# A change to a kernel

A Trainium2 kernel in Tile for eight cores. Each change is traced through the code before it is run; then its result is given, and at the end why.

## The inputs

From the reference program:

~~~python
D_MODEL = 1024
BATCH = 1
SEQ = 512
DEPTH = 2
MLA_HEADS = 8
MLA_Q_LORA = 256
MLA_KV_LORA = 128
MLA_NOPE = 64
MLA_ROPE = 32
MLA_V = 64
MLA_WIDTH = MLA_HEADS * MLA_V
DIFF_HEADS = 4
DIFF_HEAD_DIM = 64
DIFF_WIDTH = DIFF_HEADS * 2 * DIFF_HEAD_DIM
DIFF_ROT = DIFF_HEAD_DIM // 4
ROPE_THETA = 500000.0
Q_BLOCK = 128
DEEPNORM_ALPHA = (2 * DEPTH) ** 0.25
DEEPNORM_BETA = (8 * DEPTH) ** -0.25
LN_EPS = 1e-5
RMS_EPS = 1e-6
IN_SPLITS = (MLA_Q_LORA, MLA_KV_LORA, MLA_ROPE, MLA_WIDTH,
             DIFF_WIDTH, DIFF_WIDTH, DIFF_WIDTH, DIFF_WIDTH, 2 * D_MODEL)
IN_COLS = sum(IN_SPLITS)
kernel_name = "hybrid_mla_diffattn_gated_deepnorm"
_drawn_inputs = setup_float32
def setup_float32(seed: int = 0) -> dict:
    key = jax.random.key(0)
    ks = jax.random.split(key, 16)
    f32 = jnp.float32
    def nrm(k, shape, scale):
        return jax.random.normal(k, shape, f32) * scale
    return {
        "x": jax.random.normal(ks[0], (BATCH, SEQ, D_MODEL), f32),
        "w_in": nrm(ks[1], (DEPTH, D_MODEL, IN_COLS), D_MODEL ** -0.5),
        "g_q": 1.0 + nrm(ks[2], (DEPTH, MLA_Q_LORA), 0.02),
        "w_q_up": nrm(ks[3], (DEPTH, MLA_Q_LORA, MLA_HEADS * (MLA_NOPE + MLA_ROPE)), MLA_Q_LORA ** -0.5),
        "g_kv": 1.0 + nrm(ks[4], (DEPTH, MLA_KV_LORA), 0.02),
        "w_kv_up": nrm(ks[5], (DEPTH, MLA_KV_LORA, MLA_HEADS * (MLA_NOPE + MLA_V)), MLA_KV_LORA ** -0.5),
        "diff_lambda": nrm(ks[6], (DEPTH, 4, DIFF_HEAD_DIM), 0.1),
        "g_diff": 1.0 + nrm(ks[7], (DEPTH, 2 * DIFF_HEAD_DIM), 0.02),
        "w_branch_a": nrm(ks[8], (DEPTH, MLA_WIDTH, D_MODEL), MLA_WIDTH ** -0.5),
        "w_branch_b": nrm(ks[9], (DEPTH, DIFF_WIDTH, D_MODEL), DIFF_WIDTH ** -0.5),
        "b_merge": nrm(ks[10], (DEPTH, 2 * D_MODEL), 0.02),
        "w_out": nrm(ks[11], (DEPTH, D_MODEL, D_MODEL), D_MODEL ** -0.5 * DEEPNORM_BETA),
        "ln_gamma": 1.0 + nrm(ks[12], (DEPTH, D_MODEL), 0.02),
        "ln_beta": nrm(ks[13], (DEPTH, D_MODEL), 0.02),
    }
def setup_float32(seed=0):
    import zlib
    import numpy as np
    out = dict(_drawn_inputs(seed))
    spreads = {}
    factors = {'g_q': 8.0,
     'w_q_up': 3.677,
     'g_kv': 8.0,
     'w_kv_up': 3.32,
     'diff_lambda': 3.052,
     'g_diff': 8.0,
     'w_branch_a': 3.306,
     'b_merge': 8.0}
    for name, (base, spread) in spreads.items():
        noise = np.random.default_rng([zlib.crc32(name.encode()), seed]).standard_normal(out[name].shape)
        drawn = base * np.exp(spread * noise) if base else spread * noise
        out[name] = __import__('jax').numpy.asarray(drawn.astype(out[name].dtype))
    for name, factor in factors.items():
        out[name] = (out[name] * factor).astype(out[name].dtype)
    return out
def setup_inputs():
    return {k: jnp.asarray(v).astype(jnp.bfloat16) for k, v in setup_float32(0).items()}
~~~

## The kernel

This version passes the check below. Parts that the changes do not touch are left out, as marked.

~~~python
import math
import numpy as np
from concourse import mybir
import concourse.bass as bass
from concourse.replica_groups import PhysicalAddress, get_dma_mask_from_physical, logical_to_physical_core_id
BF = mybir.dt.bfloat16
HF = mybir.dt.float16
F32 = mybir.dt.float32
AF = mybir.ActivationFunctionType
ALU = mybir.AluOpType
AX = mybir.AxisListType
ROPE_THETA = 500000.0
ALPHA = 4 ** 0.25
G8 = [list(range(8))]
def input_shard_spec():
    c8 = ("core_a", "core_b", "hbm")
    return {
        "w_q_up": (None, None, c8),
        "w_kv_up": (None, None, c8),
    }
def _angles(half):
    inv = ROPE_THETA ** (-np.arange(half, dtype=np.float32) / np.float32(half))
    return np.arange(512, dtype=np.float32)[:, None] * inv.astype(np.float32)[None, :]
# ... lines 24 to 49 left out
def place(ops, tiles, pools):
    LAT = {True: 0.08, False: 0.2}
# ... lines 52 to 57 left out
    def tail(n):
        if n not in rank:
            rank[n] = by[n][2] + by[n][8] + max([tail(m) + LAT[by[m][1] == by[n][1]] for m in succ[n]], default=0.0)
        return rank[n]
# ... lines 62 to 97 left out
def kernel(tc, ins, outs):
# ... lines 99 to 111 left out
    with tc.sbuf_pool(name="const", bufs=1) as cp, \
# ... lines 113 to 116 left out
            tc.tile_pool(name="ps_s", bufs=4, space=bass.MemoryType.PSUM) as ps_s, \
            tc.tile_pool(name="ps_t", bufs=2, space=bass.MemoryType.PSUM) as ps_t, \
            tc.tile_pool(name="ps_a", bufs=2, space=bass.MemoryType.PSUM) as ps_a:
        def pS():
            return ps_s.tile([128, 512], F32, name="pS", tag="s")
        def pA():
            return ps_a.tile([128, 512], F32, name="pA", tag="a")
        def pT(dt=HF):
            return ps_t.tile([128, 1024], dt, name="pT", tag="t")
# ... lines 126 to 128 left out
        def ld(out, in_):
            if hold[0]:
                held.append((out, in_))
                return
            i = nc.sync.dma_start(out=out, in_=in_)
            if gate[0] is not None:
                tc.add_manual_dep(i.ins, gate[0].ins.name, mybir.DependencyInfo(mybir.DependencyClass.Sync, mybir.DependencyReason.DATA), reason="load order")
        xall = cp.tile([128, 4, 1024], BF, name="xall")
        idb = cp.tile([128, 128], BF, name="idb")
        wc = wp.tile([128, 8, 512], BF, name="wc")
        nc.gpsimd.memset(wc[:, :, 416:512], 0.0)
        def load_c(l):
            for j in range(2):
                ld(out=wc[:, 4 * j:4 * j + 4, 0:416], in_=w_in[l, j * 512:(j + 1) * 512, 0:416].rearrange("(k p) c -> p k c", p=128))
        def load_mla(l):
            w = wp.tile([128, 2, 96], BF, name=f"wqraw{l}")
            ld(out=w[:], in_=ins["w_q_up"][l, :, :].rearrange("(k p) c -> p k c", p=128))
            wkv = wp.tile([128, 128], BF, name=f"wkv{l}")
            ld(out=wkv[:], in_=ins["w_kv_up"][l, :, :])
            return w, wkv
        wqs = [wp.tile([128, 2, 128], BF, name=f"wq{l}") for l in range(2)]
        def prep_mla(l, after=None):
            w, wq = mraw[l][0], wqs[l]
            m_ = [nc.gpsimd.tensor_copy(out=wq[:, :, 0:96], in_=w[:]),
                  nc.gpsimd.tensor_scalar_mul(out=wq[:, :, 96:112], in0=w[:, :, 80:96], scalar1=-1.0),
                  nc.gpsimd.tensor_copy(out=wq[:, :, 112:128], in_=w[:, :, 64:80])]
            if after is not None:
                for i in m_:
                    tc.add_manual_dep(i.ins, after.ins.name, mybir.DependencyInfo(mybir.DependencyClass.NoSync, mybir.DependencyReason.SCHED_ONLY), reason="order")
        bases = (928, 1440, 1952, 2464)
        def load_d(l, j):
            w = wp.tile([128, 8, 128], BF, name=f"wd{j}", tag=f"wd{j}")
            ld(out=w[:], in_=w_in[l, :, bass.ds(hd * 128 + bases[j], 128)].rearrange("(k p) c -> p k c", p=128))
            return w
        def load_ga(l):
            wga = wp.tile([128, 8, 64], BF, name="wga", tag="wga")
            ld(out=wga[:], in_=w_in[l, :, bass.ds(pid * 64 + 416, 64)].rearrange("(k p) c -> p k c", p=128))
            return wga
        def load_gates(l):
            wg = wp.tile([128, 8, 256], BF, name="wg", tag="wg")
            for j in range(2):
                ld(out=wg[:, 4 * j:4 * j + 4, :], in_=w_in[l, j * 512:(j + 1) * 512, bass.ds(pid * 256 + 2976, 256)].rearrange("(k p) c -> p k c", p=128))
            return wg
        def load_branches(l):
            wbb = wp.tile([128, 4, 1024], BF, name="wbb", tag="wbb")
            for j in range(2):
                ld(out=wbb[:, 2 * j:2 * j + 2, :], in_=ins["w_branch_b"][l, j * 256:(j + 1) * 256, :].rearrange("(h v) c -> v h c", v=128))
            wba = wp.tile([128, 4, 1024], BF, name="wba", tag="wba")
            for j in range(2):
                ld(out=wba[:, 2 * j:2 * j + 2, :], in_=ins["w_branch_a"][l, j * 256:(j + 1) * 256, :].rearrange("(h v) c -> v h c", v=128))
            return wba, wbb
        def load_out(l):
            wo = wp2.tile([128, 8, 1024], BF, name="wo", tag="wo")
            for j in range(4):
                ld(out=wo[:, 2 * j:2 * j + 2, :], in_=ins["w_out"][l, j * 256:(j + 1) * 256, :].rearrange("(k p) c -> p k c", p=128))
            return wo
        load_c(0)
        cs = cp.tile([128, 2, 512], HF, name="cs")
        nc.gpsimd.memset(cs[:, 0, :], 1.0)
        nc.gpsimd.memset(cs[:, 1, :], 0.0)
        ld(out=idb[:], in_=idb_d[:, :])
        xo = cp.tile([128, 512], BF, name="xo")
        ld(out=xo[:], in_=ins["x"][0, bass.ds(pid * 64, 64), :].rearrange("t (h c) -> (t h) c", h=2))
        krt = cp.tile([128, 64], F32, name="krt")
        gqk = cp.tile([128, 2, 256], BF, name="gqk")
        nc.gpsimd.memset(gqk[64:128, :, 128:256], 0.0)
        for t in range(4):
            ld(out=xall[:, t, :], in_=ins["x"][0, t * 128:(t + 1) * 128, :])
            if t == 1:
                ld(out=krt[64:128, :], in_=kr_d[bass.ds(pid * 64, 64), :])
            if t == 2:
                ld(out=gqk[0:64, :, :].rearrange("p l c -> p (l c)"), in_=ins["g_q"][:, :].rearrange("l c -> (l c)").partition_broadcast(64))
        ld(out=gqk[64:128, :, 0:128], in_=ins["g_kv"][:, :].rearrange("l c -> (l c)").partition_broadcast(64).rearrange("p (l c) -> p l c", l=2))
        hmat = cp.tile([128, 4, 128], HF, name="hmat")
        ld(out=hmat[:], in_=hm_d[:, :, :])
# ... lines 204 to 210 left out
        tm = cp.tile([128, 512], F32, name="tm")
        nc.gpsimd.memset(tm[0:64, :], 1.0 / math.sqrt(96.0))
        ld(out=tm[64:128, :], in_=tm_d[:, :])
        hold[0] = True
# ... lines 215 to 217 left out
        dl = cp.tile([128, 2, 4, 64], BF, name="dl")
        ld(out=dl[:], in_=ins["diff_lambda"][:, :, :].rearrange("l a d -> (l a d)").partition_broadcast(128))
        gdr = cp.tile([128, 2, 128], BF, name="gdr")
        ld(out=gdr[:], in_=ins["g_diff"][:, :].rearrange("l d -> (l d)").partition_broadcast(128))
        bmr = cp.tile([128, 2, 2], BF, name="bmr")
# ... lines 223 to 227 left out
        pmat = cp.tile([128, 2, 128], HF, name="pmat")
        ld(out=pmat[:], in_=pm_d[:, :, :])
        pair = cp.tile([128, 128], F32, name="pair")
        ld(out=pair[:], in_=pair_d[:, :])
        lng = cp.tile([128, 2, 2, 512], BF, name="lng")
        wo = load_out(0)
        hold[0] = False
        def release(after):
            gate[0] = after
            for o, i in held:
                ld(out=o, in_=i)
            gate[0] = None
        negh = cp.tile([128, 2], F32, name="negh")
        nc.gpsimd.memset(negh[:], -0.5)
        ybs = [cp.tile([128, 8, 64], HF, name=f"ybs{l}") for l in range(2)]
        for l in range(2):
            nc.gpsimd.memset(ybs[l][:], 0.0)
        yhl = [cp.tile([128, 2, 64], HF, name=f"yhl{t}") for t in range(4)]
        for t in range(4):
            nc.gpsimd.memset(yhl[t][:], 0.0)
        wz = cp.tile([128, 512], BF, name="wz")
        nc.vector.memset(wz[:], 0.0)
        og = [cp.tile([128, 8, 256], BF, name=f"og{b}") for b in range(2)]
        for b in range(2):
            nc.vector.memset(og[b][:], 0.0)
        def warm(T, n, w=512):
            for _ in range(n):
                nc.tensor.matmul(T[:, 0:w], lhsT=wz[:, 0:128], rhs=wz[:, 0:w], start=True, stop=True)
        order = tc.manual_schedule(engines={mybir.EngineType.PE, mybir.EngineType.DVE, mybir.EngineType.Activation})
        order.__enter__()
        pid_t = nc.tensor.partition_id()
        pid_v = nc.vector.partition_id()
        par_s = nc.scalar.partition_id() % 2
        par_v = pid_v % 2
        par_t = pid_t % 2
        C = pA()
        warm(C, 10, 256)
        nc.vector.memset(C[0:64, 256:257], 16e-3)
        xTo0 = cp.tile([128, 8, 64], BF, name="xTo0")
        tp_ = pT(BF)
        for j in range(4):
            nc.tensor.transpose(tp_[:, j * 128:(j + 1) * 128], xo[:, j * 128:(j + 1) * 128], idb[:])
        nc.vector.tensor_copy(out=xTo0[:].rearrange("p (k h) f -> p k h f", h=2), in_=tp_[:, 0:512].rearrange("p (k f h) -> p k h f", k=4, h=2))
        xT = cp.tile([128, 8, 512], BF, name="xT0", tag="xTbig")
        def x_tr(T, t):
            for k in range(8):
                nc.tensor.transpose(T[:, k * 128:(k + 1) * 128], xall[:, t, k * 128:(k + 1) * 128], idb[:])
        def x_ev(T, t):
            iv = T[:].rearrange("p (k f) -> p k f", k=8)
            (nc.scalar.copy if t == 3 else nc.vector.tensor_copy)(out=xT[:, :, t * 128:(t + 1) * 128], in_=iv)
        def xt_tile():
            return ps_s.tile([128, 1024], BF, name="xt", tag="s")
        warm(C, 3, 256)
        xt0 = xt_tile()
        x_tr(xt0, 0)
        x_ev(xt0, 0)
        warm(C, 1, 256)
        def c_mm(C, lhs, wc, KO, i0, n):
            i = i0
            for k in range(8):
                for h in range(2):
                    nc.tensor.matmul(C[h * 64:(h + 1) * 64, 0:256], lhsT=lhs(k), rhs=wc[:, KO[k], h * 256:(h + 1) * 256], start=i == 0, stop=i == n - 1)
                i += 1
        colls, blocks, arrive = {}, {}, []
        def enter(key, outs_, n):
            blocks[key] = tc.collective(replica_groups=G8, shared_outs=[o[:] for o in outs_], sems=n, stream=key)
            colls[key] = blocks[key].__enter__()
        def close(key):
            blocks[key].__exit__(None, None, None)
        def a2a(dst, src, i):
            cc = colls["y"]
            inc = cc.remote_dma_broadcast_einops(dst, src, remote_sem=cc.sems[i], rearrange="R P S F -> S P R F")
            arrive.append((i, inc, dst))
        KT = [(k % 2) * 4 + k // 2 for k in range(8)]
        KO = list(range(8))
        c_mm(C, lambda k: xTo0[:, k, :], wc, KT, 0, 8)
        bmh = cp.tile([128, 2, 2], F32, name="bmh")
        kvc = cp.tile([128, 129], F32, name="kvc")
        nc.vector.memset(kvc[64:128, 128:129], math.sqrt(128e-6))
        ob = [cp.tile([128, 129], F32, name=f"ob{u}") for u in range(2)]
        for u in range(2):
            nc.vector.memset(ob[u][:, 128:129], math.sqrt(128e-5))
        gds = cp.tile([128, 2, 128], F32, name="gds")
        lam_init = [0.8 - 0.6 * math.exp(-0.3 * i) for i in range(2)]
        lpr = cp.tile([128, 2, 2, 64], F32, name="lpr")
        dlv = dl[:].rearrange("p l (a b) d -> p l a b d", b=2)
        nlam = cp.tile([128, 2], F32, name="nlam")
        lsum = cp.tile([128, 4], F32, name="lsum")
        lexp = cp.tile([128, 4], F32, name="lexp")
        late, khi = {}, []
        vd_last = [None]
        def load_ln(l):
            for i, nm in enumerate(("ln_gamma", "ln_beta")):
                for h in range(2):
                    ld(out=lng[h * 64:(h + 1) * 64, l, i, :], in_=ins[nm][l, h * 512:(h + 1) * 512].partition_broadcast(64))
        def late_loads(after):
            gate[0] = after
            late["wba"], late["wbb"] = load_branches(1)
            late["wo"] = load_out(1)
            gate[0] = None
        for l in range(2):
            last = l == 1
            nv = 1 if last else 2
            junk = sp.tile([128, 384], BF, name="junk")
            junkd = sp.tile([128, 129], BF, name="junkd")
            wq_d, wk_d, wv_d, wgb = wd
            wkv = mraw[l][1]
            def X(k, a=0, n=512):
                return xT[:, k, a:a + n] if l == 0 else xT[k // 4][:, k % 4, a:a + n]
            def xq(k, a=0, n=256):
                return (xT[:, k, :] if l == 0 else xT[k // 4][:, k % 4, :])[:, bass.ds(par_t * 256 + a, n)]
            ops = []
            def op(name, eng, dur, deps, fn, rel=0.0, alloc=None, uses=(), lat=0.0):
                ops.append((name, eng, dur, tuple(deps), fn, rel, alloc, tuple(uses), lat))
            PS = {}
            PM = 0.263
            YP = 128
            GD = HF if last else F32
            R = dict(q=7.2, kdb=0.0, qd=4.0, vd=9.0, ga=9.8, gb=11.3, gm=13.0) if l == 0 else dict(q=0.0, kdb=1.5, qd=0.0, vd=2.0, ga=2.0, gb=2.0, gm=2.0)
            qk = sp.tile([128, 768], HF, name="qk")
            qkc = sp.tile([128, 768], HF, name="qkc")
            qks = sp.tile([128, 768], HF, name="qks")
            qkr = sp.tile([128, 768], HF, name="qkr")
            ds = [sp.tile([128, 2], F32, name=f"ds{u}") for u in range(2)]
            rs = [sp.tile([128, 1], F32, name=f"rs{t}") for t in range(4)]
            rr = [sp.tile([128, 1], F32, name=f"rr{t}") for t in range(4)]
            gts = [sp.tile([128, 8, 64], GD, name=f"gts{l}{j}") for j in range(2)]
            gtg = [sp.tile([128, 8, 64], GD, name=f"gtg{l}{j}") for j in range(2)]
            o2 = [sp.tile([128, 128], F32, name=f"o2{u}") for u in range(2)]
            dr = [sp.tile([128, 2], F32, name=f"dr{u}") for u in range(2)]
            obm = [sp.tile([128, 1], F32, name=f"obm{u}") for u in range(2)]
            obr = [sp.tile([128, 1], F32, name=f"obr{u}") for u in range(2)]
            yb = [sp.tile([128, 128], HF, name=f"yb{u}") for u in range(2)]
            gsab = sp.tile([128, 512], F32, name="gsab")
            th = sp.tile([128, 512], F32, name="th")
            VD = sp.tile([128, 4, 128], HF, name="VD")
            V = sp.tile([128, 2, 256], HF, name="V")
            kh = sp.tile([128, 512], HF, name="kh")
            qh = sp.tile([128, 512], HF, name="qh")
            kl = sp.tile([128, 512], HF, name="kl")
            qf = sp.tile([128, 512], F32, name="qf")
            ql = sp.tile([128, 512], HF, name="ql")
            yas = sp.tile([YP, 8, 64], HF, name=f"yas{l}")
            yag = cp.tile([YP, 8, 64], HF, name=f"yag{l}")
            ybg = cp.tile([128, 8, 64], HF, name="ybg", tag="ybg")
            cg = sp.tile([128, 2, 2, 2, 512], HF, name="cg")
            mm_ = nc.tensor.matmul
            qs = bass.ds(par_v * 256, 256)
            ms = [sp.tile([128, 1], F32, name="ms")]
            rstd = sp.tile([128, 1], F32, name="rstd")
            ra = sp.tile([128, 32], F32, name="ra")
            rb = sp.tile([128, 32], F32, name="rb")
            cl = sp.tile([128, 256], F32, name="cl")
            chl = sp.tile([128, 2, 256], HF, name="chl")
            csend = sp.tile([128, 4 * nv, 64], HF, name=f"csend{l}")
            op("csq", "A", 0.45, [], lambda: nc.scalar.activation(out=junk[0:64, 0:257], in_=C[0:64, 0:257], func=AF.Square, scale=1.0 / 16.0, accum_out=ms[0][0:64, :]))
            def f():
                nc.vector.tensor_copy(out=kvc[64:128, 0:128], in_=C[64:128, 0:128])
                nc.vector.scalar_tensor_tensor(out=junkd[64:128, :], in0=kvc[64:128, :], scalar=1.0 / 128.0, in1=kvc[64:128, :], op0=ALU.mult, op1=ALU.mult, accum_out=ms[0][64:128, :])
            op("ckq", "D", 0.4, [], f)
            pw = []
            op("crs", "G", 0.55, ["csq", "ckq"], lambda: pw.append(nc.gpsimd.tensor_tensor(out=rstd[:], in0=ms[0][:], in1=negh[:, 0:1], op=ALU.pow)))
            def f():
                nc.vector.tensor_mul(out=ra[64:128, :], in0=C[64:128, 128:160], in1=krt[64:128, 0:32])
                nc.vector.tensor_mul(out=rb[64:128, 0:16], in0=C[64:128, 144:160], in1=krt[64:128, 32:48])
                nc.vector.tensor_mul(out=rb[64:128, 16:32], in0=C[64:128, 128:144], in1=krt[64:128, 48:64])
                for c in (192, 224):
                    nc.vector.tensor_add(out=cl[64:128, c:c + 32], in0=ra[64:128, :], in1=rb[64:128, :])
            op("ckr", "D", 0.6, ["ckq"], f)
            def f():
                nc.vector.scalar_tensor_tensor(out=cl[:, 0:192], in0=C[:, 0:192], scalar=rstd[:], in1=gqk[:, l, 0:192], op0=ALU.mult, op1=ALU.mult)
                nc.vector.scalar_tensor_tensor(out=cl[0:64, 192:256], in0=C[0:64, 192:256], scalar=rstd[0:64, :], in1=gqk[0:64, l, 192:256], op0=ALU.mult, op1=ALU.mult)
                nc.vector.tensor_copy(out=chl[:, 0, :], in_=cl[:])
                if not last:
                    nc.vector.tensor_sub(out=chl[:, 1, :], in0=cl[:], in1=chl[:, 0, :])
            op("ccl", "D", 1.15, ["crs", "ckr"], f)
            def f():
                for s in range(nv):
                    for j in range(2):
                        o = (s * 2 + j) * 128
                        nc.tensor.transpose(PS["ct"][:, o:o + 128], chl[:, s, j * 128:(j + 1) * 128], idh)
            op("ctr", "P", 0.3, ["ccl"], f, alloc=("t", "ct"), uses=["ct"])
            def f():
                cs_i = nc.scalar.copy(out=csend[:], in_=PS["ct"][:, 0:256 * nv].rearrange("p (k f) -> p k f", k=4 * nv))
                cc = colls["c"]
                inc = cc.remote_dma_broadcast_einops(cg[:, 0:nv].rearrange("p s j g (r f) -> p (s j g) r f", r=8), csend[:], remote_sem=cc.sems[0], repeat="R p k f -> S p k R f")
                cc.wait_inc(cc.sems[0], inc, acquire=[cg[:, 0:nv]])
                close("c")
                enter("y", [yag, ybg] + gtg, 4)
                if l == 0:
                    release(cs_i)
                else:
                    gate[0] = cs_i
                    late["wg"] = load_gates(1)
                    gate[0] = None
            op("cg", "A", 0.5, ["ctr"], f, uses=["ct"], lat=2.4 if last else 3.9)
            def f():
                for k in range(4):
                    mm_(PS["KD"][:], lhsT=wk_d[:, KO[k], :], rhs=X(k), start=k == 0, stop=False)
            if l == 0:
                for t in range(1, 4):
                    op(f"xt{t}", "P", 0.5, [f"xt{t - 1}"] if t > 1 else [], lambda t=t: x_tr(PS[f"xt{t}"], t), rel=(0.0, 0.0, 0.5, 1.5)[t], alloc=("s", f"xt{t}", xt_tile), uses=[f"xt{t}"])
                    op(f"xc{t}", "A" if t == 3 else "D", 0.95 if t == 3 else 0.6, [f"xt{t}"], lambda t=t: x_ev(PS[f"xt{t}"], t), uses=[f"xt{t}"])
                op("kw", "P", 0.6, ["xt3"], lambda: warm(PS["KD"], 2), rel=2.0, alloc=("s", "KD"), uses=["KD"])
                op("kw4", "P", 0.3, ["kw", "ctr"], lambda: warm(PS["KD"], 1), uses=["KD"])
                op("kda", "P", 4 * PM, ["kw4", "xc1", "xc2", "xc3"], f, rel=3.4, uses=["KD"])
            else:
                op("kda", "P", 4 * PM, [], f, alloc=("s", "KD"), uses=["KD"])
            def f():
                for k in range(4, 8):
                    mm_(PS["KD"][:], lhsT=wk_d[:, KO[k], :], rhs=X(k), start=False, stop=k == 7)
            op("kdb", "P", 4 * PM, ["kda"], f, rel=R["kdb"], uses=["KD"])
            op("kde", "A", 0.5, ["kdb"], lambda: nc.scalar.copy(out=qk[:, 256:768], in_=PS["KD"][:]), uses=["KD"])
            for h in range(2):
                def f(h=h):
                    for k in range(4 * h, 4 * h + 4):
                        mm_(PS["QD"][:, 0:256], lhsT=wq_d[:, KO[k], :], rhs=xq(k), start=k == 0, stop=k == 7)
                op(("qda", "qd")[h], "P", 2.1 * PM, ["kda"] if h == 0 else ["qda", "kdb"], f, rel=R["qd"] if l == 0 or h == 0 else 1.5, alloc=("s", "QD") if h == 0 else None, uses=["QD"])
            op("qde", "D", 0.35, ["qd"], lambda: nc.vector.tensor_scalar_mul(out=qk[:, 0:256], in0=PS["QD"][:, 0:256], scalar1=0.125), uses=["QD"])
# ... lines 447 to 454 left out
            for t in range(4):
                def f(t=t):
                    for k in range(8):
                        vd_last[0] = mm_(PS["VD"][:, t * 128:(t + 1) * 128], lhsT=X(k, t * 128, 128), rhs=wv_d[:, KO[k], :], start=k == 0, stop=k == 7)
                    if l == 1 and t == 2:
                        late_loads(vd_last[0])
                op(f"vd{t}", "P", 0.53, [f"vd{t - 1}"] if t else ["kdb"], f, rel=R["vd"], alloc=("a", "VD") if t == 0 else None, uses=["VD"])
            op("vde", "A", 0.5, ["vd3"], lambda: nc.scalar.copy(out=VD[:], in_=PS["VD"][:].rearrange("p (t v) -> p t v", t=4)), uses=["VD"])
            for t in range(4):
                def f(t=t):
                    for k in range(8):
                        mm_(PS["G"][:, t * 64:(t + 1) * 64], lhsT=X(k, t * 128, 128), rhs=wga[:, KO[k], :], start=k == 0, stop=k == 7)
                op(f"ga{t}", "P", 0.3, [f"ga{t - 1}"] if t else ["vd0"], f, rel=R["ga"], alloc=("a", "G") if t == 0 else None, uses=["G"])
            for u in range(2):
                def f(u=u):
                    for k in range(8):
                        mm_(PS["G"][:, 256 + u * 128:256 + (u + 1) * 128], lhsT=xq(k, u * 128, 128), rhs=wgb[:, KO[k], :], start=k == 0, stop=k == 7)
                op(f"gb{u}", "P", 0.53, ["ga3" if u == 0 else "gb0"], f, rel=R["gb"], uses=["G"])
            op("gth", "A", 0.5, ["gb1"], lambda: nc.scalar.activation(out=th[:], in_=PS["G"][:], func=AF.Tanh, scale=0.5), uses=["G"])
            op("gs", "D", 0.6, ["gth"], lambda: nc.vector.scalar_tensor_tensor(out=gsab[:], in0=th[:], scalar=1.0, in1=PS["G"][:], op0=ALU.add, op1=ALU.mult), uses=["G"])
            gsb = sp.tile([128, 256], F32, name="gsb")
            def f():
                for u in range(2):
                    nc.gpsimd.tensor_mul(out=gsb[:, u * 128:(u + 1) * 128], in0=gsab[:, 256 + u * 128:256 + (u + 1) * 128], in1=gds[:, l, :])
            op("gsb", "G", 0.85, ["gs"] + (["lam1"] if l == 0 else []), f)
            def soft_ops(n, sdep, rs_ap, out_key, ev):
                st_ = {}
                def f1():
                    st_["nm"] = pp.tile([128, 1], F32, name="nm", tag="nm")
                    nc.vector.reduce_max(st_["nm"][:], PS[n][:], axis=AX.X, negate=True)
                def f2():
                    st_["P"] = pp.tile([128, 512], HF, name="P", tag="P")
                    nc.scalar.activation(out=st_["P"][:], in_=PS[n][:], func=AF.Exp, bias=st_["nm"][:], accum_out=rs_ap)
                def f3():
                    for k in range(4):
                        nc.tensor.transpose(PS["T" + n][:, k * 128:(k + 1) * 128], st_["P"][:, k * 128:(k + 1) * 128], idh)
                def f4():
                    st_["PT"] = pp.tile([128, 4, 128], HF, name="PT", tag="PT")
                    iv = PS["T" + n][:, 0:512].rearrange("p (k f) -> p k f", k=4)
                    if ev == "A":
                        nc.scalar.copy(out=st_["PT"][:], in_=iv)
                    else:
                        nc.vector.tensor_copy(out=st_["PT"][:], in_=iv)
                op("x" + n, "D", 0.6, [sdep], f1, uses=[n])
                op("e" + n, "A", 0.67, ["x" + n], f2, uses=[n])
# ... lines 500 to 506 left out
                    def f(u=u, m=m, n=n):
                        ml_ = slice(m * 64, (m + 1) * 64)
                        mm_(PS[n][:], lhsT=qkr[ml_, u * 128:(u + 1) * 128], rhs=qkr[ml_, 256:768], start=True, stop=True)
                    op("m" + n, "P", PM, ["ka", "qa"] + (["mS00"] if n != "S00" else []), f, alloc=("s", n), uses=[n])
                    st_ = soft_ops(n, "m" + n, ds[u][:, m:m + 1], "p" + n, "D")
                    def f(u=u, m=m, st_=st_):
                        o = u * 256 + m * 128
                        for k in range(4):
                            mm_(PS[f"OD{u}"][:, o:o + 128], lhsT=st_["PT"][:, k, :], rhs=VD[:, k, :], start=k == 0, stop=k == 3)
                    op(f"v{n}", "P", 0.26, ["p" + n, "vde"] + ([f"v{sdst[-1]}"] if m else ["ga0"]), f, alloc=(("a", "s")[u], f"OD{u}") if not m else None, uses=[f"OD{u}"])
                    sdst.append(n)
            def f():
                i = 0
                for s in range(nv):
                    for j in range(2):
                        mm_(PS["Q"][:], lhsT=wq[:, j, :], rhs=cg[:, s, j, 0, :], start=i == 0, stop=i == 2 * nv - 1)
                        i += 1
            op("q", "P", 2 * nv * PM, ["cg", "wqp"], f, rel=R["q"], alloc=("s", "Q"), uses=["Q"])
            def f():
                for s in range(nv):
                    mm_(PS["K"][0:64, :], lhsT=wkv[:, 0:64], rhs=cg[:, s, 0, 1, :], start=s == 0, stop=s == nv - 1)
            op("k", "P", nv * PM, ["q"], f, alloc=("s", "K"), uses=["K"])
            def f():
                for t in range(4):
                    for s in range(nv):
                        mm_(PS["VO"][:, t * 64:(t + 1) * 64], lhsT=cg[:, s, 0, 1, t * 128:(t + 1) * 128], rhs=wkv[:, 64:128], start=s == 0, stop=s == nv - 1)
            op("v", "P", 0.3, ["k"], f, alloc=("s", "VO"), uses=["VO"])
            op("khr", "G", 0.6, ["cg"], lambda: nc.gpsimd.tensor_copy(out=kh[64:128, :], in_=cg[64:128, 0, 1, 1, :]), rel=R["q"])
            if last:
                op("qh", "D", 0.6, ["q"], lambda: nc.vector.tensor_mul(out=qh[:], in0=PS["Q"][:], in1=tm[:]), uses=["Q"])
                op("kh", "A", 0.5, ["k"], lambda: nc.scalar.copy(out=kh[0:64, :], in_=PS["K"][0:64, :]), uses=["K"])
                sdeps = ["qh", "kh", "khr"]
            else:
                op("qf", "D", 0.6, ["q"], lambda: nc.vector.tensor_mul(out=qf[:], in0=PS["Q"][:], in1=tm[:]), uses=["Q"])
                op("qh", "A", 0.5, ["qf"], lambda: nc.scalar.copy(out=qh[:], in_=qf[:]))
                op("kh", "A", 0.5, ["k"], lambda: nc.scalar.copy(out=kh[0:64, :], in_=PS["K"][0:64, :]), uses=["K"])
                op("kl", "D", 0.6, ["kh"], lambda: nc.vector.tensor_sub(out=kl[0:64, :], in0=PS["K"][0:64, :], in1=kh[0:64, :]), uses=["K"])
                op("klr", "G", 0.6, ["khr"], lambda: khi.append(nc.gpsimd.tensor_copy(out=kl[64:128, :], in_=cg[64:128, 1, 1, 1, :])))
                op("ql", "D", 0.6, ["qh"], lambda: nc.vector.tensor_sub(out=ql[:], in0=qf[:], in1=qh[:]))
                sdeps = ["qh", "kh", "khr", "kl", "klr", "ql"]
            def f():
                nc.scalar.copy(out=V[:, 0, :], in_=PS["VO"][:, 0:256])
            op("vh", "A", 0.27, ["v"], f, uses=["VO"])
            if not last:
                op("vl", "D", 0.35, ["vh"], lambda: nc.vector.tensor_sub(out=V[:, 1, :], in0=PS["VO"][:, 0:256], in1=V[:, 0, :]), uses=["VO"])
            for t in range(4):
                n = f"M{t}"
                def f(t=t, n=n):
                    sl = slice(t * 128, (t + 1) * 128)
                    mm_(PS[n][:], lhsT=qh[:, sl], rhs=kh[:], start=True, stop=last)
                    if not last:
                        mm_(PS[n][:], lhsT=qh[:, sl], rhs=kl[:], start=False, stop=False)
                        mm_(PS[n][:], lhsT=ql[:, sl], rhs=kh[:], start=False, stop=True)
                op("m" + n, "P", PM if last else 3 * PM, sdeps + (["v"] if t == 3 else []), f, alloc=("s", n), uses=[n])
                st_ = soft_ops(n, "m" + n, rs[t][:], "p" + n, "A" if t == 3 else "D")
                def f(t=t, st_=st_):
                    i = 0
                    for k in range(4):
                        for s in range(nv):
                            mm_(PS[f"O{t % 2}"][:, t * 64:(t + 1) * 64], lhsT=st_["PT"][:, k, :], rhs=V[:, s, k * 64:(k + 1) * 64], start=i == 0, stop=i == 4 * nv - 1)
                            i += 1
                op("v" + n, "P", 0.13 * nv, ["p" + n, "vh" if last else "vl"] + ([f"y{t - 2}"] if t > 1 else []), f, alloc=("s", f"O{t}") if t < 2 else None, uses=[f"O{t % 2}"])
                def f(t=t):
                    Ot = PS[f"O{t % 2}"][:, t * 64:(t + 1) * 64]
                    nc.vector.scalar_tensor_tensor(out=yhl[t][:, bass.ds(par_v, 1), :].rearrange("p o v -> p (o v)"), in0=Ot, scalar=rr[t][:], in1=gsab[:, t * 64:(t + 1) * 64], op0=ALU.mult, op1=ALU.mult)
# ... lines 572 to 574 left out
                def f(h=h):
                    for t in (2 * h, 2 * h + 1):
                        nc.tensor.transpose(PS[f"ya{h}"][0:YP, (t % 2) * 128:(t % 2 + 1) * 128], yhl[t][:].rearrange("p o v -> p (o v)"), idh)
                op(f"yt{h}", "P", 0.14, ["y0", "y1", "pM3"] if h == 0 else ["y2", "y3", "yt0"], f, alloc=("t", f"ya{h}"), uses=[f"ya{h}"])
            op("ye0", "A", 0.27, ["yt0"], lambda: nc.scalar.copy(out=yas[:, 0:4, :], in_=PS["ya0"][0:YP, 0:256].rearrange("p (s f) -> p s f", s=4)), uses=["ya0"])
            def f():
                nc.vector.tensor_copy(out=yas[:, 4:8, :], in_=PS["ya1"][0:YP, 0:256].rearrange("p (s f) -> p s f", s=4))
                a2a(yag[:], yas[:], 0)
            op("ye1", "D", 0.2, ["yt1", "ye0"], f, uses=["ya1"], lat=5.0)
            for u in range(2):
                def f(u=u):
                    nc.vector.reciprocal(dr[u][:], ds[u][:])
                    nc.vector.tensor_scalar_mul(out=dr[u][:, 1:2], in0=dr[u][:, 1:2], scalar1=nlam[:, l:l + 1])
                op(f"dr{u}", "D", 0.25, [f"eS{u}0", f"eS{u}1", "lam"], f)
                op(f"o2{u}", "A", 0.26, [f"dr{u}", f"vS{u}1"], lambda u=u: nc.scalar.activation(out=o2[u][:], in_=PS[f"OD{u}"][:, u * 256 + 128:u * 256 + 256], func=AF.Copy, scale=dr[u][:, 1:2]), uses=[f"OD{u}"])
                op(f"ob{u}", "D", 0.27, [f"o2{u}"], lambda u=u: nc.vector.scalar_tensor_tensor(out=ob[u][:, 0:128], in0=PS[f"OD{u}"][:, u * 256:u * 256 + 128], scalar=dr[u][:, 0:1], in1=o2[u][:], op0=ALU.mult, op1=ALU.add), uses=[f"OD{u}"])
                op(f"oq{u}", "A", 0.3, [f"ob{u}"], lambda u=u: nc.scalar.activation(out=junk[:, 0:129], in_=ob[u][:], func=AF.Square, scale=1.0 / math.sqrt(128.0), accum_out=obm[u][:]))
                def f(u=u):
                    nc.gpsimd.tensor_tensor(out=obr[u][:], in0=obm[u][:], in1=negh[:, 0:1], op=ALU.pow)
                op(f"or{u}", "G", 0.55, [f"oq{u}"], f)
                op(f"yb{u}", "D", 0.27, [f"or{u}", "gsb"], lambda u=u: nc.vector.scalar_tensor_tensor(out=yb[u][:], in0=ob[u][:, 0:128], scalar=obr[u][:], in1=gsb[:, u * 128:(u + 1) * 128], op0=ALU.mult, op1=ALU.mult))
            def f():
                for u in range(2):
                    nc.tensor.transpose(PS["yb"][:, u * 128:(u + 1) * 128], yb[u][:], idh)
            op("ybt", "P", 0.14, ["yb0", "yb1"], f, alloc=("t", "yb"), uses=["yb"])
            def f():
                ye = nc.scalar.copy(out=ybs[l][:, bass.ds(par_s * 4, 4), :], in_=PS["yb"][:, 0:256].rearrange("p (s f) -> p s f", s=4))
                a2a(ybg[:], ybs[l][:], 1)
                if l == 1:
                    gate[0] = ye
                    load_ln(1)
                    gate[0] = None
# ... lines 607 to 609 left out
                    def f(j=j, q_=q_):
                        for k in (q_,):
                            mm_(PS[f"GM{j}"][:], lhsT=(late["wg"] if last else wg)[:, KO[k], j * 128:(j + 1) * 128], rhs=X(k), start=k == 0, stop=k == 7)
                    prev = [f"gm{j}{q_ - 1}"] if q_ else (["yt1", "gm07"] if j else ["k"])
                    op(f"gm{j}{q_}", "P", PM, prev, f, rel=R["gm"], alloc=("s", f"GM{j}") if q_ == 0 else None, uses=[f"GM{j}"])
                def f(j=j):
                    nc.scalar.activation(out=gts[j][:], in_=PS[f"GM{j}"][:].rearrange("p (s f) -> p s f", s=8), func=AF.Tanh, scale=0.5, bias=bmh[:, l, j:j + 1])
                    a2a(gtg[j][:], gts[j][:], 2 + j)
                op(f"gt{j}", "A", 0.57, [f"gm{j}7"] + (["lam1"] if l == 0 else []), f, uses=[f"GM{j}"], lat=0.0 if j == 0 else 2.0)
            wq = wqs[l]
            if l == 0:
                op("wqp", "G", 0.7, ["crs"], lambda: prep_mla(0, pw[0]), rel=4.5)
                def f():
                    for i in range(2):
                        m_ = nc.gpsimd.tensor_mul(out=lpr[:, i], in0=dlv[:, i, :, 0, :], in1=dlv[:, i, :, 1, :])
                        tc.add_manual_dep(m_.ins, khi[0].ins.name, mybir.DependencyInfo(mybir.DependencyClass.NoSync, mybir.DependencyReason.SCHED_ONLY), reason="order")
                op("lam0", "G", 0.8, ["klr"], f, rel=17.0)
                def f():
                    m_ = nc.gpsimd.tensor_scalar_mul(out=bmh[:], in0=bmr[:], scalar1=0.5)
                    tc.add_manual_dep(m_.ins, khi[0].ins.name, mybir.DependencyInfo(mybir.DependencyClass.NoSync, mybir.DependencyReason.SCHED_ONLY), reason="order")
                    prep_mla(1, khi[0])
                    for i in range(2):
                        m_ = nc.gpsimd.tensor_scalar_mul(out=gds[:, i, :], in0=gdr[:, i, :], scalar1=1.0 - lam_init[i])
                        tc.add_manual_dep(m_.ins, khi[0].ins.name, mybir.DependencyInfo(mybir.DependencyClass.NoSync, mybir.DependencyReason.SCHED_ONLY), reason="order")
                op("lam1", "G", 2.0, ["lam0"], f)
                def f():
                    nc.vector.reduce_sum(lsum[:], lpr[:].rearrange("p l a d -> p (l a) d"), axis=AX.X)
                    nc.scalar.activation(out=lexp[:], in_=lsum[:], func=AF.Exp)
                    for i in range(2):
                        nc.vector.tensor_sub(out=nlam[:, i:i + 1], in0=lexp[:, 2 * i + 1:2 * i + 2], in1=lexp[:, 2 * i:2 * i + 1])
                        nc.vector.tensor_scalar_add(out=nlam[:, i:i + 1], in0=nlam[:, i:i + 1], scalar1=-lam_init[i])
# ... lines 641 to 652 left out
            else:
                xT = [cp.tile([128, 4, 512], HF, name=f"xT1{b}") for b in range(2)]
# ... lines 655 to 657 left out
            SPLIT = 384
            OUT = [pA(), pA()]
            cols = [slice(0, SPLIT), slice(SPLIT, 512)]
            wid = [SPLIT, 512 - SPLIT]
            for b in range(2):
# ... lines 663 to 666 left out
                else:
                    nc.tensor.matmul(o_, lhsT=hmat[:, 2, :], rhs=x1h[:, cols[b]], start=True, stop=False)
                    nc.tensor.matmul(o_, lhsT=hmat[:, 2, :], rhs=x1l[:, cols[b]], start=False, stop=False)
                    nc.tensor.matmul(o_, lhsT=hmat[:, 3, :], rhs=x1h[:, cols[b]], start=False, stop=False)
            mb = sp.tile([128, 2, 4, 64], F32, name="mb")
            ma = sp.tile([128, 2, 4, 64], F32, name="ma")
            mh = [sp.tile([128, 4, 64], HF, name=f"mh{b}") for b in range(2)]
            ZA = [None, None]
            yap = sp.tile([128, 4, 64], HF, name="yap")
            ybo = sp.tile([128, 4, 64], HF, name="ybo")
            ZB = [pS(), pS()]
# ... lines 678 to 680 left out
            for b in range(2):
                ZA[b] = pS()
                for d in range(4):
                    c0 = (2 * d + b) * 128
                    for r in range(4):
                        i_ = nc.tensor.matmul(ZA[b][:, d * 64:(d + 1) * 64], lhsT=wba[:, r, c0:c0 + 128], rhs=yap[:, r, :], start=r == 0, stop=r == 3)
                if b == 0:
                    za_i = i_
                for d in range(4):
                    c0 = (2 * d + b) * 128
                    for h in range(4):
                        nc.tensor.matmul(ZB[b][:, d * 64:(d + 1) * 64], lhsT=wbb[:, h, c0:c0 + 128], rhs=ybo[:, h, :], start=h == 0, stop=h == 3)
            if l == 0:
                gate[0] = za_i
# ... lines 695 to 701 left out
            for b in range(2):
                zv = [z[b][:, 0:256].rearrange("p (d f) -> p d f", d=4) for z in (ZA, ZB)]
                nc.vector.scalar_tensor_tensor(out=ma[:, b], in0=gtg[b][:, 0:4, :], scalar=1.0, in1=zv[0], op0=ALU.add, op1=ALU.mult)
                nc.vector.scalar_tensor_tensor(out=mb[:, b], in0=gtg[b][:, 4:8, :], scalar=1.0, in1=zv[1], op0=ALU.add, op1=ALU.mult)
                nc.vector.tensor_add(out=mh[b][:], in0=ma[:, b], in1=mb[:, b])
            def out_mm(b, o):
                for r in range(4):
                    for h in range(2):
                        c0 = h * 512 + (SPLIT if b else 0)
                        nc.tensor.matmul(OUT[b][h * 64:(h + 1) * 64, 0:wid[b]], lhsT=mh[o][:, r, :], rhs=wo[:, 2 * r + o, c0:c0 + wid[b]], start=False, stop=o == 1 and r == 3)
            out_mm(0, 0)
            out_mm(1, 0)
            SP = pS()
            W = pS()
            for b in range(2):
                out_mm(b, 1)
            sm = [sp.tile([128, 1], F32, name=f"sm{b}") for b in range(2)]
            sq = [sp.tile([128, 1], F32, name=f"sq{b}") for b in range(2)]
# ... lines 720 to 725 left out
            warm(W, 2, 256)
            nc.tensor.matmul(SP[:, 1:2], lhsT=pair[:], rhs=sq[0][:], start=True, stop=False)
            nc.tensor.matmul(SP[:, 0:1], lhsT=pair[:], rhs=sm[1][:], start=False, stop=False)
            nc.tensor.matmul(SP[:, 1:2], lhsT=pair[:], rhs=sq[1][:], start=False, stop=False)
            nc.tensor.matmul(SP[:, 0:1], lhsT=pair[:], rhs=sm[0][:], start=False, stop=True)
            mu = sp.tile([128, 1], F32, name="mu")
            mu2 = sp.tile([128, 1], F32, name="mu2")
            var = sp.tile([128, 1], F32, name="var")
            nc.vector.tensor_copy(out=mu[:], in_=SP[:, 0:1])
            nc.vector.tensor_mul(out=mu2[:], in0=mu[:], in1=mu[:])
            nc.vector.scalar_tensor_tensor(out=var[:], in0=SP[:, 1:2], scalar=16e-5, in1=mu2[:], op0=ALU.add, op1=ALU.subtract)
            warm(W, 0 if last else 7)
            rst = sp.tile([128, 1], F32, name="rst")
            nc.gpsimd.tensor_tensor(out=rst[:], in0=var[:], in1=negh[:, 0:1], op=ALU.pow)
            zc = sp.tile([128, 512], F32, name="zc")
            for b in range(2):
                nc.vector.scalar_tensor_tensor(out=zc[:, cols[b]], in0=OUT[b][:, 0:wid[b]], scalar=mu[:], in1=lng[:, l, 0, cols[b]], op0=ALU.subtract, op1=ALU.mult)
            halves = [slice(0, 256), slice(256, 512)]
            if last:
                xf = [sp.tile([128, 256], BF, name=f"xf{b}") for b in range(2)]
                for b, hs in enumerate(halves):
                    nc.vector.scalar_tensor_tensor(out=xf[b][:], in0=zc[:, hs], scalar=rst[:], in1=lng[:, l, 1, hs], op0=ALU.mult, op1=ALU.add)
                order.__exit__(None, None, None)
                cc = colls["o"]
# ... lines 750 to 766 left out
            else:
                x1h = cp.tile([128, 512], HF, name="x1h")
                x1l = cp.tile([128, 512], HF, name="x1l")
                xTl = [cp.tile([128, 4, 64], HF, name=f"xTl{b}") for b in range(2)]
                xTh = [cp.tile([128, 4, 64], HF, name=f"xTh{b}") for b in range(2)]
                cc = colls["x"]
                for b, hs in enumerate(halves):
                    tx = pT()
                    nc.vector.scalar_tensor_tensor(out=x1h[:, hs], in0=zc[:, hs], scalar=rst[:], in1=lng[:, l, 1, hs], op0=ALU.mult, op1=ALU.add)
                    for j in range(2):
                        nc.tensor.transpose(tx[:, j * 128:(j + 1) * 128], x1h[:, b * 256 + j * 128:b * 256 + (j + 1) * 128], idh)
                    xc_i = nc.scalar.copy(out=xTh[b][:], in_=tx[:, 0:256].rearrange("p (k f) -> p k f", k=4))
                    inc = cc.remote_dma_broadcast_einops(xT[b][:].rearrange("p k (r f) -> p k r f", r=8), xTh[b][:], remote_sem=cc.sems[b], repeat="R p k f -> S p k R f")
                for b in range(2):
                    cc.wait_inc(cc.sems[b], inc, acquire=[xT[b][:]])
                close("x")
                gate[0] = xc_i
                wd1[2] = load_d(1, 2)
                wd1[3] = load_d(1, 3)
                gate[0] = None
                C = pA()
                nc.vector.memset(C[0:64, 256:257], 16e-3)
                KO = KT
                for hs in halves:
                    nc.vector.scalar_tensor_tensor(out=zc[:, hs], in0=zc[:, hs], scalar=rst[:], in1=lng[:, l, 1, hs], op0=ALU.mult, op1=ALU.add)
                    nc.vector.tensor_sub(out=x1l[:, hs], in0=zc[:, hs], in1=x1h[:, hs])
                c_mm(C, lambda k: xTh[k // 4][:, k % 4, :], wc, KO, 0, 16)
                for b, hs in enumerate(halves):
                    tx = pT()
                    for j in range(2):
                        nc.tensor.transpose(tx[:, j * 128:(j + 1) * 128], x1l[:, b * 256 + j * 128:b * 256 + (j + 1) * 128], idh)
                    nc.scalar.copy(out=xTl[b][:], in_=tx[:, 0:256].rearrange("p (k f) -> p k f", k=4))
                c_mm(C, lambda k: xTl[k // 4][:, k % 4, :], wc, KO, 8, 16)
                wd, wga = wd1, wga1
~~~

## The check

Each version is built for the chip and then run in the instruction-level simulator with its race detector on. The run must end, and the outputs must be finite and agree with the reference within bounds. A version can fail by a data race, a semaphore race, a deadlock, NaN or inf, wrong values, a read of memory that it has not written, or a refusal by the build. The simulator fills memory that was never written with NaN and refuses most reads of bytes that still belong to an earlier tile. Tile gives a tile its slot at its first write; tiles of one tag take their slots in the order in which the code first writes them, while other ready work may be reordered; a deadlock over slots is found when the kernel is built.

## Change 1, to the kernel above

~~~diff
--- before.py
+++ after.py
@@ -191,7 +191,6 @@
         ld(out=xo[:], in_=ins["x"][0, bass.ds(pid * 64, 64), :].rearrange("t (h c) -> (t h) c", h=2))
         krt = cp.tile([128, 64], F32, name="krt")
         gqk = cp.tile([128, 2, 256], BF, name="gqk")
-        nc.gpsimd.memset(gqk[64:128, :, 128:256], 0.0)
         for t in range(4):
             ld(out=xall[:, t, :], in_=ins["x"][0, t * 128:(t + 1) * 128, :])
             if t == 1:
@@ -261,6 +260,7 @@
         par_v = pid_v % 2
         par_t = pid_t % 2
         C = pA()
+        C2 = pA()
         warm(C, 10, 256)
         nc.vector.memset(C[0:64, 256:257], 16e-3)
         xTo0 = cp.tile([128, 8, 64], BF, name="xTo0")
@@ -274,7 +274,7 @@
                 nc.tensor.transpose(T[:, k * 128:(k + 1) * 128], xall[:, t, k * 128:(k + 1) * 128], idb[:])
         def x_ev(T, t):
             iv = T[:].rearrange("p (k f) -> p k f", k=8)
-            (nc.scalar.copy if t == 3 else nc.vector.tensor_copy)(out=xT[:, :, t * 128:(t + 1) * 128], in_=iv)
+            (nc.scalar.copy if t in (1, 3) else nc.vector.tensor_copy)(out=xT[:, :, t * 128:(t + 1) * 128], in_=iv)
         def xt_tile():
             return ps_s.tile([128, 1024], BF, name="xt", tag="s")
         warm(C, 3, 256)
@@ -282,11 +282,11 @@
         x_tr(xt0, 0)
         x_ev(xt0, 0)
         warm(C, 1, 256)
-        def c_mm(C, lhs, wc, KO, i0, n):
+        def c_mm(lhs, wc, KO, i0, n):
             i = i0
             for k in range(8):
                 for h in range(2):
-                    nc.tensor.matmul(C[h * 64:(h + 1) * 64, 0:256], lhsT=lhs(k), rhs=wc[:, KO[k], h * 256:(h + 1) * 256], start=i == 0, stop=i == n - 1)
+                    nc.tensor.matmul((C, C2)[h][h * 64:(h + 1) * 64, 0:256], lhsT=lhs(k), rhs=wc[:, KO[k], h * 256:(h + 1) * 256], start=i == 0, stop=i == n - 1)
                 i += 1
         colls, blocks, arrive = {}, {}, []
         def enter(key, outs_, n):
@@ -300,7 +300,7 @@
             arrive.append((i, inc, dst))
         KT = [(k % 2) * 4 + k // 2 for k in range(8)]
         KO = list(range(8))
-        c_mm(C, lambda k: xTo0[:, k, :], wc, KT, 0, 8)
+        c_mm(lambda k: xTo0[:, k, :], wc, KT, 0, 8)
         bmh = cp.tile([128, 2, 2], F32, name="bmh")
         kvc = cp.tile([128, 129], F32, name="kvc")
         nc.vector.memset(kvc[64:128, 128:129], math.sqrt(128e-6))
@@ -382,25 +382,25 @@
             csend = sp.tile([128, 4 * nv, 64], HF, name=f"csend{l}")
             op("csq", "A", 0.45, [], lambda: nc.scalar.activation(out=junk[0:64, 0:257], in_=C[0:64, 0:257], func=AF.Square, scale=1.0 / 16.0, accum_out=ms[0][0:64, :]))
             def f():
-                nc.vector.tensor_copy(out=kvc[64:128, 0:128], in_=C[64:128, 0:128])
+                nc.vector.tensor_copy(out=kvc[64:128, 0:128], in_=C2[64:128, 0:128])
                 nc.vector.scalar_tensor_tensor(out=junkd[64:128, :], in0=kvc[64:128, :], scalar=1.0 / 128.0, in1=kvc[64:128, :], op0=ALU.mult, op1=ALU.mult, accum_out=ms[0][64:128, :])
             op("ckq", "D", 0.4, [], f)
             pw = []
             op("crs", "G", 0.55, ["csq", "ckq"], lambda: pw.append(nc.gpsimd.tensor_tensor(out=rstd[:], in0=ms[0][:], in1=negh[:, 0:1], op=ALU.pow)))
             def f():
-                nc.vector.tensor_mul(out=ra[64:128, :], in0=C[64:128, 128:160], in1=krt[64:128, 0:32])
-                nc.vector.tensor_mul(out=rb[64:128, 0:16], in0=C[64:128, 144:160], in1=krt[64:128, 32:48])
-                nc.vector.tensor_mul(out=rb[64:128, 16:32], in0=C[64:128, 128:144], in1=krt[64:128, 48:64])
+                nc.vector.tensor_mul(out=ra[64:128, :], in0=C2[64:128, 128:160], in1=krt[64:128, 0:32])
+                nc.vector.tensor_mul(out=rb[64:128, 0:16], in0=C2[64:128, 144:160], in1=krt[64:128, 32:48])
+                nc.vector.tensor_mul(out=rb[64:128, 16:32], in0=C2[64:128, 128:144], in1=krt[64:128, 48:64])
                 for c in (192, 224):
                     nc.vector.tensor_add(out=cl[64:128, c:c + 32], in0=ra[64:128, :], in1=rb[64:128, :])
             op("ckr", "D", 0.6, ["ckq"], f)
             def f():
-                nc.vector.scalar_tensor_tensor(out=cl[:, 0:192], in0=C[:, 0:192], scalar=rstd[:], in1=gqk[:, l, 0:192], op0=ALU.mult, op1=ALU.mult)
-                nc.vector.scalar_tensor_tensor(out=cl[0:64, 192:256], in0=C[0:64, 192:256], scalar=rstd[0:64, :], in1=gqk[0:64, l, 192:256], op0=ALU.mult, op1=ALU.mult)
+                nc.vector.scalar_tensor_tensor(out=cl[64:128, 0:128], in0=C2[64:128, 0:128], scalar=rstd[64:128, :], in1=gqk[64:128, l, 0:128], op0=ALU.mult, op1=ALU.mult)
+                nc.vector.scalar_tensor_tensor(out=cl[0:64, :], in0=C[0:64, 0:256], scalar=rstd[0:64, :], in1=gqk[0:64, l, :], op0=ALU.mult, op1=ALU.mult)
                 nc.vector.tensor_copy(out=chl[:, 0, :], in_=cl[:])
                 if not last:
                     nc.vector.tensor_sub(out=chl[:, 1, :], in0=cl[:], in1=chl[:, 0, :])
-            op("ccl", "D", 1.15, ["crs", "ckr"], f)
+            op("ccl", "D", 1.15, ["crs", "ckr"] + (["xc2"] if l == 0 else []), f)
             def f():
                 for s in range(nv):
                     for j in range(2):
@@ -408,7 +408,7 @@
                         nc.tensor.transpose(PS["ct"][:, o:o + 128], chl[:, s, j * 128:(j + 1) * 128], idh)
             op("ctr", "P", 0.3, ["ccl"], f, alloc=("t", "ct"), uses=["ct"])
             def f():
-                cs_i = nc.scalar.copy(out=csend[:], in_=PS["ct"][:, 0:256 * nv].rearrange("p (k f) -> p k f", k=4 * nv))
+                cs_i = nc.vector.tensor_copy(out=csend[:], in_=PS["ct"][:, 0:256 * nv].rearrange("p (k f) -> p k f", k=4 * nv))
                 cc = colls["c"]
                 inc = cc.remote_dma_broadcast_einops(cg[:, 0:nv].rearrange("p s j g (r f) -> p (s j g) r f", r=8), csend[:], remote_sem=cc.sems[0], repeat="R p k f -> S p k R f")
                 cc.wait_inc(cc.sems[0], inc, acquire=[cg[:, 0:nv]])
@@ -420,14 +420,14 @@
                     gate[0] = cs_i
                     late["wg"] = load_gates(1)
                     gate[0] = None
-            op("cg", "A", 0.5, ["ctr"], f, uses=["ct"], lat=2.4 if last else 3.9)
+            op("cg", "D", 0.35, ["ctr"], f, uses=["ct"], lat=2.4 if last else 3.9)
             def f():
                 for k in range(4):
                     mm_(PS["KD"][:], lhsT=wk_d[:, KO[k], :], rhs=X(k), start=k == 0, stop=False)
             if l == 0:
                 for t in range(1, 4):
                     op(f"xt{t}", "P", 0.5, [f"xt{t - 1}"] if t > 1 else [], lambda t=t: x_tr(PS[f"xt{t}"], t), rel=(0.0, 0.0, 0.5, 1.5)[t], alloc=("s", f"xt{t}", xt_tile), uses=[f"xt{t}"])
-                    op(f"xc{t}", "A" if t == 3 else "D", 0.95 if t == 3 else 0.6, [f"xt{t}"], lambda t=t: x_ev(PS[f"xt{t}"], t), uses=[f"xt{t}"])
+                    op(f"xc{t}", "A" if t != 2 else "D", 0.95 if t != 2 else 0.6, [f"xt{t}"] + (["ckr"] if t == 2 else []), lambda t=t: x_ev(PS[f"xt{t}"], t), uses=[f"xt{t}"])
                 op("kw", "P", 0.6, ["xt3"], lambda: warm(PS["KD"], 2), rel=2.0, alloc=("s", "KD"), uses=["KD"])
                 op("kw4", "P", 0.3, ["kw", "ctr"], lambda: warm(PS["KD"], 1), uses=["KD"])
                 op("kda", "P", 4 * PM, ["kw4", "xc1", "xc2", "xc3"], f, rel=3.4, uses=["KD"])
@@ -785,16 +785,17 @@
                 wd1[3] = load_d(1, 3)
                 gate[0] = None
                 C = pA()
+                C2 = pA()
                 nc.vector.memset(C[0:64, 256:257], 16e-3)
                 KO = KT
                 for hs in halves:
                     nc.vector.scalar_tensor_tensor(out=zc[:, hs], in0=zc[:, hs], scalar=rst[:], in1=lng[:, l, 1, hs], op0=ALU.mult, op1=ALU.add)
                     nc.vector.tensor_sub(out=x1l[:, hs], in0=zc[:, hs], in1=x1h[:, hs])
-                c_mm(C, lambda k: xTh[k // 4][:, k % 4, :], wc, KO, 0, 16)
+                c_mm(lambda k: xTh[k // 4][:, k % 4, :], wc, KO, 0, 16)
                 for b, hs in enumerate(halves):
                     tx = pT()
                     for j in range(2):
                         nc.tensor.transpose(tx[:, j * 128:(j + 1) * 128], x1l[:, b * 256 + j * 128:b * 256 + (j + 1) * 128], idh)
                     nc.scalar.copy(out=xTl[b][:], in_=tx[:, 0:256].rearrange("p (k f) -> p k f", k=4))
-                c_mm(C, lambda k: xTl[k // 4][:, k % 4, :], wc, KO, 8, 16)
+                c_mm(lambda k: xTl[k // 4][:, k % 4, :], wc, KO, 8, 16)
                 wd, wga = wd1, wga1
~~~

### Trace

1. The hunks, in order.
 - The `memset` of `gqk[64:128, :, 128:256]` to zero is removed.
 - `C2 = pA()` is added: pool `ps_a`, tag `a`, 2 slots of one bank each.
 - `x_ev` goes to ScalarE for t = 1 as well as t = 3.
 - `c_mm` drops its tile argument. Its h = 0 matmul writes `C[0:64, 0:256]` and its h = 1 matmul writes `C2[64:128, 0:256]`. The call in the prologue follows.
 - `ckq` and `ckr` read `C2[64:128]`.
 - `ccl` writes `cl[64:128, 0:128]` from `C2` and `cl[0:64, 0:256]` from `C`. In layer 0 it also depends on `xc2`.
 - `cg` copies `ct` to `csend` on VectorE, and its op entry becomes "D".
 - The `xc` ops: t = 1 and 3 on "A", and t = 2 on "D" after `ckr`.
 - At the end of layer 0, `C2 = pA()` is added and two `c_mm` calls follow the new signature.

2. Do the two halves of `c_mm` still accumulate correctly? In the prologue i0 = 0, n = 8. At k = 0 both halves have `start=True`; k = 4 has neither flag; k = 7 has `stop=True`. The h = 0 group covers quadrants 0 and 1 of `C`'s bank and h = 1 covers quadrants 2 and 3 of `C2`'s bank. By the Trainium skill's page on PSUM, a first matmul clears bits over its bank and the quadrants it writes, so neither group disturbs the other. In layer 1, n = 16: the first call runs i = 0 to 7, the second i = 8 to 15, and only i = 0 starts. The accumulation holds.

3. Is column 256 of `C` still good? `nc.vector.memset(C[0:64, 256:257], 16e-3)` is kept in both layers. `csq` reads `C[0:64, 0:257]`, which is the memset column plus the h = 0 output. A start flag clears bits, not data. Nothing reads `C2`'s column 256: `ckq` and `ccl` read 0:128 and `ckr` reads 128:160, all inside the h = 1 output. Closed.

4. Does `c_mm` see the right tiles? It closes over `C` and `C2` in `kernel`. Layer 1's calls follow both `C = pA()` and `C2 = pA()`, so they write the new pair. Layer 1's op bodies read those same names after the rebinding. Closed.

5. Can tag `a` deadlock, having 2 slots with both now taken? First writes run `C` (warm), `C2` (`c_mm`), then `VD`, `G`, `OD0`. `VD` needs a slot whose last reader is `ccl`. In layer 0 `ccl` waits for `crs`, `ckr` and `xc2`; `xc2` needs `xt2` on TensorE, released at 0.5, whereas `vd0` has rel 9.0 and follows `kdb`, which follows `kda`, `kw4` and `ctr`. So `ccl` comes ahead of `vd0`.
 In layer 1 `vd0` follows `kdb` (rel 1.5) and has rel 2.0, while `ccl` depends only on `csq`, `ckq`, `crs` and `ckr`, with no TensorE op after `vd0` among them. The bookkeeping inside `place` is partly left out, but the printed dependencies give no cycle.
 At the boundary, `C` and `C2` replace the two `OUT` tiles, whose printed last reads are the first `zc` writes on VectorE, earlier in code. No cycle shows.

6. Is the move of `cg` to VectorE legal? Its input is `PS["ct"]` in PSUM, its output fp16 in SBUF, and both are open to VectorE. `release(cs_i)` and `gate[0] = cs_i` take any instruction handle. `ct` is the output of transposes ordered by `ctr`. Closed.

7. Do the new `xc` ops clash? `xc1` on ScalarE writes `xT[:, :, 128:256]` and `xc2` on VectorE writes 256:384; `xt1` and `xt2` are separate live tiles of tag `s`, hence separate banks. `kda` still waits for `xc1`, `xc2` and `xc3`. `xc2` waits on `ckr`, which waits on `ckq` only, so `ccl` after `xc2` makes no loop. Closed.

8. Are the operands of the new `ccl` legal? The first instruction takes `C2` from PSUM at partition 64, `rstd[64:128, :]` and `gqk[64:128, l, 0:128]`, both starting at partition 64. The second takes `C[0:64, 0:256]`, `rstd[0:64, :]` and `gqk[0:64, l, :]`. Each has one PSUM tensor input. `gqk[64:128, l, 0:128]` is loaded from `g_kv` and `gqk[0:64]` from `g_q`. Since no printed read touches `gqk[64:128, :, 128:256]` any more, removing that memset leaves no unwritten `gqk` read.

9. What did that zero area do before? The old line `cl[:, 0:192] = C[:, 0:192] * rstd * gqk[:, l, 0:192]` put zero in `cl[64:128, 128:192]`, since `gqk` was zero there. Who writes those bytes now? `cl` is 128 x 256.
 - Rows 0 to 63: columns 0 to 255, by `cl[0:64, :]`.
 - Rows 64 to 127: columns 0 to 127, by the first `ccl` instruction.
 - Rows 64 to 127: `ckr` loops `for c in (192, 224)` and writes 192:224, then 224:256.
 - Rows 64 to 127, columns 128 to 191: no printed writer.
 The block is 64 x 64 fp32, 256 bytes per partition on 64 partitions.

10. Is that block read? `nc.vector.tensor_copy(out=chl[:, 0, :], in_=cl[:])` reads all 128 x 256 of `cl`, in the same op. In layer 0 `tensor_sub` reads it again for `chl[:, 1, :]`. `cl` is a fresh `sp` tile in each layer and the left-out lines sit away from its definition and the `ccl` body, so the printed code leaves the block unwritten at its first read in layer 0.

11. Does the data matter later? Transpose j = 1 sends columns 128 to 191 to partitions 0 to 63 of `ct`, and tokens 64 to 127 become the g = 1 half. That lands in `cg[0:64, s, 1, 1, :]`. `q` reads g = 0, `k` and `v` read j = 0, `khr` and `klr` read `cg[64:128, ..., 1, 1, :]`. So the block's own destination is unused by the arithmetic. The transpose is, by the Trainium skill's page on TensorE, a matmul against the identity in transpose mode; whether a NaN spreads to other columns there is not stated. The read in `tensor_copy` happens earlier regardless, and the check fails such a read of unwritten memory.

12. Weighing. Accumulation, slots, engines and dependencies hold as far as printed. The missing writer of `cl[64:128, 128:192]` is certain on every schedule and is met at the first `tensor_copy` of `ccl` in layer 0. The forecast is a read of memory never written; the same bytes being reported as NaN on the way is the second choice, and a pass would need the unused block to go unnoticed.

Verdict before the run: it reads memory that it has not written, or goes out of bounds (chance of passing: 6 in 100).

### Result

The version read memory that it had not written, or went out of bounds.

~~~text
concourse.bass_interp.WorkerFailure: Worker process crashed during simulation: 1 (exit code 1), 2 (exit code 1), 3 (exit code 1), 4 (exit code 1), 5 (exit code 1), 6 (exit code 1), 7 (exit code 1), 8 (exit code 1)
Worker 1 raised RuntimeError: Attempt to read data for sbuf tensor cl_311 (id: 104) accessed memory that's partially uninitialized
(The other workers' errors are in this exception's `raised`, and on stderr.)
~~~

## Trying a fix

Steps 9 and 10 found this fault: worker 1's message names `cl_311`, partially uninitialized, which is `cl` with rows 64 to 127, columns 128 to 191 unwritten when `chl` copies it. A zero fill in `ckr`, before `ccl`, supplies the block. The other workers' errors are not shown.

~~~diff
--- before.py
+++ after.py
@@ -392,4 +392,5 @@
                 nc.vector.tensor_mul(out=rb[64:128, 0:16], in0=C2[64:128, 144:160], in1=krt[64:128, 32:48])
                 nc.vector.tensor_mul(out=rb[64:128, 16:32], in0=C2[64:128, 128:144], in1=krt[64:128, 48:64])
+                nc.vector.memset(cl[64:128, 128:192], 0.0)
                 for c in (192, 224):
                     nc.vector.tensor_add(out=cl[64:128, c:c + 32], in0=ra[64:128, :], in1=rb[64:128, :])
~~~

With columns 0:128, 128:192 and 192:256 now written on rows 64 to 127, and all 256 on rows 0 to 63, `cl` is complete in both layers. The fill restores the old zeros, stays on VectorE ahead of `ccl`, and takes no new tile. A second fault could still show in the two-bank split, the order of the slots of tag `a` or an output behind the early stop, but the trace found none. Chance of passing: 90 in 100.

The patched version passed the check.

The run confirms that the unwritten block of `cl` was the fault and that the split, the moved copies and the `xc2` order pass with it filled; the patched version was not run on a chip. The patch cures the fault and keeps the whole change. It adds one VectorE instruction per layer, inside `ckr`, whose entry of 0.6 was left as it was. No other printed tile shows the same gap.

## Why change 1 failed

The rule comes from the check: a read such as this `tensor_copy` of `cl` may not touch bytes that nothing wrote, whether or not the arithmetic uses them. Before the change one instruction wrote `cl[:, 0:192]` on all rows, and the zeroed part of `gqk` made the block a product with zero. The two writes that replace it leave out columns 128 to 191 of rows 64 to 127. The removed `memset` of `gqk` is not itself the fault: no printed instruction reads that part of `gqk` any more, and keeping it would not have written the block of `cl`.

Harm on a chip is unclear. The block itself ends in `cg[0:64, s, 1, 1, :]`, which no printed op reads. But the Trainium skill's TensorE page gives a transpose as `out = in.T @ identity`; if stale bits were NaN or inf and were really multiplied by zero, they would reach the q columns of the same output rows, which `q` reads. That was not run.

The trace in hindsight. Steps 9 and 10 decided it: the writers of `cl` were listed by rows and columns, and the full-width read was set against them. The recount agrees: 64 rows by 64 columns, 256 bytes per partition.

Step 11 is false in "tokens 64 to 127 become the g = 1 half": each core holds 64 tokens, and rows 64 to 127 are the kv rows of those same tokens. The destination it gives is right.

Step 5 rested partly on the left-out body of `place`. The failing run stopped early, but the patched version keeps the `C`/`C2` split, the moved copies and their dependencies, so the doubts of steps 2 to 7 close for the checker. Whether NaN spreads through a chip's transpose stays open.

To carry over. When a write is split or narrowed, list the rows and columns that all the writes of the tile cover together and compare them with every later read of the tile, including reads whose values the arithmetic does not use.
